# A change to a kernel

A Trainium2 kernel in raw Bass. Each change is traced through the code before it is run; then its result is given, and at the end why.

## The inputs

From the reference program:

~~~python
D_MODEL = 1024
BATCH = 1
SEQ = 1024
DEPTH = 1
CONV_WIDTH = D_MODEL
CONV_K = 3
N_Q_HEADS = 16
N_KV_HEADS = 4
HEAD_DIM = 64
ATTN_WIDTH = N_Q_HEADS * HEAD_DIM
KV_WIDTH = N_KV_HEADS * HEAD_DIM
WINDOW = 128
BLOCK = 128
N_BRANCHES = 2
EPS = 1e-6
NEG_INF = -1e30
IN_SIZES = (CONV_WIDTH, CONV_WIDTH, CONV_WIDTH, CONV_WIDTH,
            ATTN_WIDTH, KV_WIDTH, KV_WIDTH, ATTN_WIDTH,
            N_BRANCHES * D_MODEL)
IN_COLS = sum(IN_SIZES)
SPLIT_POINTS = tuple(int(c) for c in np.cumsum(IN_SIZES)[:-1])
N_MEM = 256
MIX_WIDTH = D_MODEL
POOL_WIDTH = MIX_WIDTH // 2
POOL_GROUPS = 4
POOL_GROUP_DIM = POOL_WIDTH // POOL_GROUPS
POOL_WINDOWS = (2, 4, 8, 16)
GLA_VALUE_WIDTH = MIX_WIDTH - POOL_WIDTH
GLA_KEY_WIDTH = GLA_VALUE_WIDTH // 2
GLA_HEADS = 4
GLA_DK = GLA_KEY_WIDTH // GLA_HEADS
GLA_DV = GLA_VALUE_WIDTH // GLA_HEADS
GLA_GATE_RANK = 16
GLA_GATE_NORMALIZER = 16.0
GLA_CHUNK = 64
OFF_Q = POOL_WIDTH
OFF_K = OFF_Q + GLA_KEY_WIDTH
XATTN_HEADS = 4
def setup_inputs(seed=0):
    out = dict(first_inputs(seed))
    for name, value in second_inputs(seed + 1).items():
        if name != "x":
            out[name + "_2"] = value
    return out
def setup_inputs(seed=0):
    import zlib
    import numpy as np
    out = dict(_drawn_inputs(seed))
    spreads = {}
    factors = {'q_norm_g': 8.0,
     'k_norm_g': 8.0,
     'sinks': 25.643,
     'gate_b': 8.0,
     'gk_b_2': 3.309,
     'gla_norm_w_2': 3.01,
     'norm_xattn_w_2': 8.0,
     'norm_mem_w_2': 7.201,
     'ffn_conv_b_2': 46.766,
     'norm_ffn_w_2': 8.0}
    for name, (base, spread) in spreads.items():
        noise = np.random.default_rng([zlib.crc32(name.encode()), seed]).standard_normal(out[name].shape)
        drawn = base * np.exp(spread * noise) if base else spread * noise
        out[name] = __import__('jax').numpy.asarray(drawn.astype(out[name].dtype))
    for name, factor in factors.items():
        out[name] = (out[name] * factor).astype(out[name].dtype)
    return out
~~~

## The kernel

This version passes the check below. Parts that the changes do not touch are left out, as marked.

~~~python
from contextlib import ExitStack
from itertools import accumulate
import concourse.bass as bass
from concourse import mybir
F32 = mybir.dt.float32
F32R = mybir.dt.float32r
U32 = mybir.dt.uint32
ALU = mybir.AluOpType
ACT = mybir.ActivationFunctionType
AX_X = mybir.AxisListType.X
P = 128
D = 1024
S = 1024
KT = D // P
HALF = 512
# ... lines 16 to 18 left out
V_C, B_C, C_C, Z_C, Q_C, K_C, V_A, Z_A, G_A, G_B = 0, 8, 16, 24, 32, 40, 42, 44, 52, 60
HEADS, KV, DH = 16, 4, 64
MEM = 256
POOL_WINDOWS = (2, 4, 8, 16)
CHUNK = 64
XHEADS, XD = 4, 256
FF = 2816
FF_TILES = FF // P
FF_GROUPS = (8, 8, 6)
Q_TILES = (2, 3, 4, 5, 6, 7, 10, 11)
# ... lines 29 to 36 stand in the diff
UNIT_END = tuple(accumulate(UNIT_STEPS))
def unit_at(step):
    u = next(u for u in range(UNITS) if UNIT_END[u] >= step)
    return u, 2 * (step - UNIT_END[u] + UNIT_STEPS[u]) <= UNIT_STEPS[u]
HALVES_DONE = [unit_at(KT * (m + 1)) for m in range(2 * FILL_IN)]
# ... lines 42 to 48 stand in the diff
T_P = T_WO + 8
T_GL = T_P + 4
T_QK = T_GL + 1
T_V = T_QK + 4
T_R = T_V + 4
T_W2P = T_R + 4
T_WO2 = T_W2P + 8
# ... lines 56 to 103 left out
def hybrid_then_mixer_kernel(nc, x, norm_g, w_in, conv_w, q_norm_g, k_norm_g, sinks, w_conv_out, w_attn_out,
# ... lines 105 to 109 left out
    with ctx:
# ... lines 111 to 117 left out
        A, B, C, DD, E = (base0 + n * BIG for n in range(5))
        WRING = base0 + 5 * BIG
# ... lines 120 to 127 left out
        whi = [at(f"whi{n}", [P, KT, P], F32R, WRING + (2 + n) * wbytes) for n in range(2)]
        wlo = [at(f"wlo{n}", [P, KT, P], F32R, WRING + (4 + n) * wbytes) for n in range(2)]
# ... lines 130 to 166 left out
        TMP = top[0]
# ... lines 168 to 173 left out
        fill = [at(f"filler{n}", [P, S], F32, a) for n, a in enumerate((TMP, TMP + 4 * S, E + 24576, E + 28672))]
# ... lines 175 to 179 left out
        xss, xroot, xinv = (at(name, [P, NB], F32, TMP + 13824 + 32 * n)
                            for n, name in enumerate(("x_square_sums", "x_root", "x_inverse")))
# ... lines 182 to 216 left out
        cbx = [at(f"c_form_term{n}", [P, HALF], F32, a) for n, a in enumerate((TMP + 12352, late - 1536))]
        cu2 = at("conv_u", [P, 2, S + 2], F32, TMP)
        cvb = at("c_form_v", [P, HALF], F32, late - 1536)
        tv = at("conv_result", [P, S], F32, E + 28672)
        zg = at("o_gate", [P, S], F32, TMP + 8224)
# ... lines 222 to 227 left out
        gate = [at(f"gate{n}", [P, S], F32, a) for n, a in enumerate((TMP + 8224, TMP))]
        h1 = at("h1", [P, HALF], F32, TMP + 12352)
        A, B, C, DD, E = C, DD, E, A, B
# ... lines 231 to 262 left out
        rth = [at(f"r_tanh{n}", [P, HALF], F32, at_) for n, at_ in enumerate((TMP + 12 * S, TMP + 8 * S))]
        go = [at(f"go{n}", [P, 4, P], F32, at_)
              for n, at_ in enumerate((TMP + 10 * S, E + 14336, TMP + 8 * S))]
# ... lines 266 to 278 left out
        xroot3, xpos, xneg = (at(name, [P, NB], F32, TMP + 12 * S + 32 * n)
                              for n, name in enumerate(("x3_root", "x3_inverse", "x3_minus_inverse")))
# ... lines 281 to 299 left out
        bx = [at(f"form_term{n}", [P, HALF], F32, a) for n, a in enumerate((TMP + 12352, late - 1536))]
# ... lines 301 to 309 left out
        y = at("y", [P, NB, D], F32, B)
        gfin = at("gfin", [P, D], F32, C)
        ojunk = at("out_squares", [P, NB, P], F32, C + 4 * D)
        HB = NB // 2
        osq = at("out_square_sums", [P, NB, KT], F32, C + 8 * D)
        osum, oroot, oinv = (at(name, [P, NB], F32, C + 8 * D + 1024 + 32 * n)
                             for n, name in enumerate(("out_sum", "out_root", "out_inverse")))
# ... lines 317 to 322 stand in the diff
        s_par = sem("params_loaded")
        s_par2 = sem("later_params_loaded")
        s_x = [sem(f"x_loaded{n}") for n in range(4)]
        s_const = sem("consts_built")
        s_w = [sem(f"weights_loaded{n}") for n in range(2)]
        s_whi = sem("weights_hi")
        s_wlo = sem("weights_lo")
        s_acc = sem("acc_ready")
        s_free = sem("acc_free")
# ... lines 332 to 451 left out
        s_c = sem("form_results")
        s_tap0 = sem("ffn_first_tap")
        s_tap = sem("ffn_conv_done")
# ... lines 455 to 463 left out
        V_BANKS = (4, 5, 4, 5)
        SUM_BANKS = (4, 6)
        ring = list(range(15)) + ["r0", 15, "r1"]
        CONSTS, LATE_CONSTS = 16, 35
        def tiles(w):
            return w.rearrange("(k p) (t n) -> p k t n", p=P, n=P)
        w1 = tiles(w_in[0])
# ... lines 471 to 483 stand in the diff
        vo_spill = nc.dram_tensor("mem_v_out_spill", [P, KT * KT * P], F32).ap()\
            .rearrange("p (f k n) -> p f k n", f=KT, k=KT)
        f_spill = nc.dram_tensor("ffn_spill", [P, FF_TILES * S], F32).ap().rearrange("p (t s) -> p t s", t=FF_TILES)
        LASTP = FORM_PAIRS - 1
        C_LAST = C_PAIRS - 1
        C_PAIR = [16 * ((T_YB + 1 - n) // 2 + 1) for n in range(2)]
        W_PAIR = [16 * ((T_DN + 1 - n) // 2 + 1 + C_PAIRS) for n in range(2)]
        BRAW0, BU0, AS0, AHI0, M0, CP0, R0 = 16, 8, 4 * C_PAIRS, 7 * C_PAIRS, 7 * C_PAIRS + 1, 3 * C_PAIRS, 4 * C_PAIRS
# ... lines 492 to 520 left out
        def _(sp):
            def load(t, slot, src):
                if not isinstance(t, int) or t >= 2:
                    sp.wait_ge(s_wlo, t - 1)
                k = src.shape[1]
                sp.dma_start(wraw[slot][:, 0:k, :], src).then_inc(s_w[slot], 16)
            def loads(t0, n, *srcs):
                m = len(srcs)
                with sp.Fori(0, n // m) as i:
                    for j, (w, c, step) in enumerate(srcs):
                        load(m * i + (t0 + j), (t0 + j) % 2, w[:, :, bass.ds(i * step + c, 1), :]
# ... lines 532 to 536 left out
            load(0, 0, w1[:, :, K_C, :])
            load_x(0)
            load_x(1)
            load(1, 1, w1[:, :, K_C + 1, :])
            load_x(2)
            load_x(3)
            for f in range(KT):
                sp.wait_ge(s_xc, f + 5)
                sp.dma_start(spill_v[:, f, :], xt32[:, f, :]).then_inc(s_spill, 16)
            for t in range(2, T_F):
# ... lines 547 to 557 stand in the diff
            load_conv(0, 0)
            sp.wait_ge(s_wlo, T_YB)
            load_conv(0, 1)
            wa, wc = tiles(w_attn_out[0]), tiles(w_conv_out[0])
            for p in range(C_PAIRS):
                sp.wait_ge(s_as, 4 * p + 4)
                sp.wait_ge(s_alo, 7 * p + 3)
                if p < C_LAST:
                    load_conv(p + 1, 0)
                else:
                    load(T_YB, T_YB % 2, wa[:, :, 0, :])
# ... lines 569 to 571 left out
                else:
                    load(T_YB + 1, (T_YB + 1) % 2, wa[:, :, 1, :])
            for n in range(2, 8):
                load(T_YB + n, (T_YB + n) % 2, wa[:, :, n, :])
# ... lines 576 to 585 left out
            load(T_GL, T_GL % 2, w2g[:, :, 0, :])
# ... lines 587 to 592 left out
            for j in range(len(X_TILES) + KT):
                t = T_XQ + j
                if j < len(X_TILES):
# ... lines 596 to 603 left out
                    else:
                        load(t, t % 2, {"q": wq, "k": wkv, "v": wkv[:, :, KT:, :]}[kind][:, :, n, :])
                else:
# ... lines 607 to 609 left out
                    load(t, t % 2, vo_spill[:, f, :, :])
# ... lines 611 to 624 left out
            def next_pair(p, stored=None, last=False):
                sp.wait_ge(s_as, 4 * p + (AS0 + 4))
                sp.wait_ge(s_alo, 7 * p + (AHI0 + 3))
                if last:
                    load(T_DN, T_DN % 2, wd[:, :, 0, :])
# ... lines 630 to 634 left out
                if last:
                    load(T_DN + 1, (T_DN + 1) % 2, wd[:, :, 1, :])
# ... lines 637 to 640 left out
            for n in range(PLAIN):
                load(T_FF + 2 * n, G0, gate_of(n))
                load(T_FF + 2 * n + 1, G1, gate_of(n + FF_TILES))
# ... lines 644 to 656 left out
            for r, done in enumerate((3, 3, 4, 7)):
# ... lines 658 to 664 left out
            load(T_DN + 2, T_DN % 2, wd[:, :, 2, :])
            store_f(FF_TILES - 1)
            load(T_DN + 3, (T_DN + 1) % 2, wd[:, :, 3, :])
# ... lines 668 to 685 left out
        def _(pool):
            built = Tally(pool, s_const)
            built.link(pool.memset(ident[:, :], 0.0))
            built.link(pool.affine_select(out=ident[:, :], in_=ident[:, :], compare_op=ALU.not_equal, fill=1.0,
# ... lines 690 to 699 left out
            built.link(pool.affine_select(out=mask_rest[:, :], in_=mask_rest[:, :], compare_op=ALU.is_gt, fill=NEG,
                                          base=0, pattern=[[1, 2 * P]], channel_multiplier=-1))
            built.link(pool.affine_select(out=mask_rest[:, :], in_=mask_rest[:, :], compare_op=ALU.is_ge, fill=NEG,
# ... lines 703 to 726 left out
            def store_filler(j):
                pool.wait_ge(s_free, 2 * (T_F + j) + 2)
                pool.dma_start(fill_spill[:, j, :], fill[j % 4][:, :]).then_inc(FILLED[j % 4], 16)
# ... lines 730 to 742 left out
            for u in range(UNITS):
                for m in range(1, 2 * FILL_IN, 2):
# ... lines 745 to 749 left out
                    load_x_again(0)
            load_x_again(1)
            store_filler(FILL_IN)
            store_o(NB - 1)
            load_x_again(2)
            for j in range(FILL_IN + 1, FILLERS):
                store_filler(j)
# ... lines 757 to 771 stand in the diff
                    q, f = 64 * (h % 2), 2 * g + h // 2
                    pool.dma_start(o32[q:q + 64, f:KT:4, :], o_parts[g, :, h:KT:4, :]).then_inc(OB, 16)
            for n in range(4):
                pool.wait_ge(FILLED[n], RING)
            for p in range(C_PAIRS + 1):
# ... lines 777 to 786 stand in the diff
            for f in range(KT):
                pool.dma_start(ycraw[:, f, :], conv_spill[:, f, :]).then_inc(s_conv_back[f], 16)
            for n in range(2, 2 * KT):
                load_gate(n)
            built.link(pool.memset(cmask[:, :], 1.0))
            built.link(pool.affine_select(out=cmask[:, :], in_=cmask[:, :], compare_op=ALU.is_ge, fill=0.0,
                                          base=0, pattern=[[1, P]], channel_multiplier=-1))
            built.link(pool.memset(cmask[0:CHUNK, CHUNK:P], 0.0))
# ... lines 795 to 820 left out
            for j, (kind, n) in enumerate(X_TILES):
# ... lines 822 to 829 left out
        def _(pe):
            def each(sem, base):
                return lambda k, h: None if h else (sem, base + k + 1)
            def dense(t, slot, hi, lo, k_tiles=KT, ready=None, free=None):
                pe.wait_ge(s_wlo, t + 1)
                for h in range(2):
                    pe.wait_ge(s_free, 2 * t + (h - 3 if free is None else free[h]))
                    acc = ps(2 * slot + h)
                    for k in range(k_tiles):
                        if ready is not None and ready(k, h) is not None:
                            pe.wait_ge(*ready(k, h))
                        xh, xl = hi[:, k, h * HALF:(h + 1) * HALF], lo[:, k, h * HALF:(h + 1) * HALF]
                        pe.matmul(acc, whi[slot][:, k, :], xh, start=(k == 0), stop=False)
                        pe.matmul(acc, whi[slot][:, k, :], xl, start=False, stop=False)
                        last = pe.matmul(acc, wlo[slot][:, k, :], xh, start=False, stop=(k == k_tiles - 1))
# ... lines 845 to 854 left out
            def ring_bank(user):
# ... lines 856 to 858 left out
                if at_ >= 4:
# ... lines 860 to 862 left out
                    elif before >= KT:
                        pe.wait_ge(s_xc, before - 3)
                    elif before % 2:
# ... lines 866 to 881 left out
            def key_step(t, n):
# ... lines 883 to 885 left out
                xh, xl = (x[:, k, h * HALF:(h + 1) * HALF] for x in (xhi, xlo))
                pe.matmul(ps(2 * t + h), whi[t][:, k, :], xh, start=(k == 0), stop=False)
                pe.matmul(ps(2 * t + h), whi[t][:, k, :], xl, start=False, stop=False)
                last = pe.matmul(ps(2 * t + h), wlo[t][:, k, :], xh, start=False, stop=(k == KT - 1))
# ... lines 890 to 945 left out
            for t in range(3, T_F):
# ... lines 947 to 985 left out
                for kb in range(2):
                    pe.matmul(ps(3), vst[:, b + kb, g, :], pthi[:, kb, :], start=(kb == 0), stop=False)
                    last = pe.matmul(ps(3), vst[:, b + kb, g, :], ptlo[:, kb, :], start=False, stop=(kb == 1))
                last.then_inc(s_o, 1)
            def filler(first, end):
                for step in range(first, end):
                    m, k = step // KT, step % KT
# ... lines 993 to 1003 stand in the diff
                if u == 2:
                    pe.wait_ge(s_qvar, 2)
                if u >= 2:
                    turn(u - 2)
                if u >= 3:
                    weigh(u - 3)
                filler(UNIT_END[u] - UNIT_STEPS[u], UNIT_END[u])
# ... lines 1011 to 1019 left out
            filler(FILL_IN * FILL_STEPS, (FILL_IN + 1) * FILL_STEPS)
            turn(UNITS - 1)
            weigh(UNITS - 2)
            filler((FILL_IN + 1) * FILL_STEPS, (FILL_IN + 2) * FILL_STEPS)
            weigh(UNITS - 1)
            filler((FILL_IN + 2) * FILL_STEPS, FILLERS * FILL_STEPS)
            pe.wait_ge(s_sf, UNITS)
            pe.wait_ge(s_od, UNITS)
            for n in range(2 * C_PLAIN):
                t = T_X + n
                dense(t, t % 2, xhi, xlo, free=(-2, -1) if n == 0 else (-2, -1) if n == 1 else None)
            def conv_product(a, b, to, p, q, inc=1):
# ... lines 1032 to 1040 left out
                for k in range(CHK):
                    if p == 0 and b == "t4":
                        pe.wait_ge(s_klo, FORM0 + 12 + k + 1)
                    xh, xl = cform_of(b, k)
                    pe.matmul(o, cahi[a][:, k, :], xh, start=(k == 0 and not onto), stop=False, skip_group_check=True)
                    pe.matmul(o, cahi[a][:, k, :], xl, start=False, stop=False, skip_group_check=True)
                    last = pe.matmul(o, calo[a][:, k, :], xh, start=False, stop=(k == CHK - 1), skip_group_check=True)
                last.then_inc(s_m, inc)
            def conv_step(p, q):
# ... lines 1050 to 1059 left out
                else:
                    if p:
                        pe.wait_ge(s_c, 4 * p - 2)
# ... lines 1063 to 1065 left out
                pe.wait_ge(s_c, 4 * p + 1)
                conv_product("s4", "b22", "z", p, q)
            conv_product("a11", "b11", "x", 0, 0)
            for p in range(C_PAIRS):
                conv_step(p, p % 2)
            for n in range(8):
                if n == 1:
                    pe.wait_ge(s_c, 4 * C_LAST + 2)
# ... lines 1074 to 1088 left out
            for h in range(2):
                pe.wait_ge(s_free, 2 * T_GL + (h - 3))
                for k in range(KT):
                    for n, x in enumerate((x2hi, x2lo)):
                        last = pe.matmul(ps(2 * slot + h)[0:32, :], whi[slot][:, k, 0:32],
# ... lines 1094 to 1122 left out
            def last_r_steps(h, steps):
                t, slot = T_W2P - 1, (T_W2P - 1) % 2
                for k in steps:
                    xh, xl = (x[:, k, h * HALF:(h + 1) * HALF] for x in (x2hi, x2lo))
                    pe.matmul(ps(2 * slot + h), whi[slot][:, k, :], xh, start=(k == 0), stop=False)
                    pe.matmul(ps(2 * slot + h), whi[slot][:, k, :], xl, start=False, stop=False)
                    last = pe.matmul(ps(2 * slot + h), wlo[slot][:, k, :], xh, start=False, stop=(k == KT - 1))
# ... lines 1130 to 1190 left out
            def part(t, h, acc, hi, lo, sem, value, steps=range(4)):
                slot = t % 2
                pe.wait_ge(s_wlo, t + 1)
                for k in steps:
                    pe.wait_ge(sem, value if value else k + 1)
                    xh, xl = hi[:, k, h * HALF:(h + 1) * HALF], lo[:, k, h * HALF:(h + 1) * HALF]
                    pe.matmul(acc, whi[slot][:, k, :], xh, start=(k == 0), stop=False)
                    pe.matmul(acc, whi[slot][:, k, :], xl, start=False, stop=False)
                    last = pe.matmul(acc, wlo[slot][:, k, :], xh, start=False, stop=(k == 3))
# ... lines 1200 to 1249 left out
            def mem_tile(t, slot):
# ... lines 1251 to 1253 left out
                for k in range(KT):
                    pe.matmul(acc, whi[slot][:, k, :], mthi[:, k, :], start=(k == 0), stop=False)
                    pe.matmul(acc, whi[slot][:, k, :], mtlo[:, k, :], start=False, stop=False)
                    last = pe.matmul(acc, wlo[slot][:, k, :], mthi[:, k, :], start=False, stop=(k == KT - 1))
                last.then_inc(s_acc, 2)
            def mem_v_out(t, slot, n):
# ... lines 1260 to 1262 left out
                for a in range(2):
                    pe.wait_ge(s_free, 2 * t + (a - 3))
                    for k in range(2):
                        vh, vl = (w[:, 2 * h + k, a * P:(a + 1) * P] for w in (mvhi, mvlo))
                        wh, wl = (w[slot][:, 4 * k:4 * k + 4, :].rearrange("p b n -> p (b n)") for w in (whi, wlo))
# ... lines 1268 to 1271 left out
            def x_tile(j):
# ... lines 1273 to 1276 left out
                elif kind == "o":
# ... lines 1278 to 1322 left out
            def first_out(h):
# ... lines 1324 to 1326 left out
                for k in range(KT):
                    if k == 6:
                        pe.wait_ge(s_x_pt_lo, 14 + 2 * h)
                    xh, xl = xphi[:, k, h * HALF:(h + 1) * HALF], xplo[:, k, h * HALF:(h + 1) * HALF]
                    pe.matmul(ps(2 * slot + h), whi[slot][:, k, :], xh, start=(k == 0), stop=False)
                    pe.matmul(ps(2 * slot + h), whi[slot][:, k, :], xl, start=False, stop=False)
                    last = pe.matmul(ps(2 * slot + h), wlo[slot][:, k, :], xh, start=False, stop=(k == KT - 1))
# ... lines 1334 to 1354 left out
            def form_product(a, b, to, p, q, inc=1):
# ... lines 1356 to 1361 left out
                for k in range(HK):
                    if first and b == "t4":
                        pe.wait_ge(s_xlo, 36 + k + 1)
                    xh, xl = form_of(b, k)
                    pe.matmul(o, ahi[a][:, k, :], xh, start=(k == 0 and not onto), stop=False, skip_group_check=True)
                    pe.matmul(o, ahi[a][:, k, :], xl, start=False, stop=False, skip_group_check=True)
                    last = pe.matmul(o, alo[a][:, k, :], xh, start=False, stop=(k == HK - 1), skip_group_check=True)
                last.then_inc(s_m, inc)
            def form_step(p, q, first=False, last=False):
# ... lines 1371 to 1379 left out
                else:
                    if not first:
                        pe.wait_ge(s_c, 4 * p + (R0 - 2))
# ... lines 1383 to 1385 left out
                pe.wait_ge(s_c, 4 * p + (R0 + 1))
# ... lines 1387 to 1394 left out
            def down_tile(t, slot, n0):
                pe.wait_ge(s_wlo, t + 1)
                for h in range(2):
                    pe.wait_ge(s_free, 2 * t + (h - 3))
                    for k in range(8):
                        pe.wait_ge(s_ffn_lo, n0 + k + 1)
                        xh, xl = fhi[n0 + k][:, h * HALF:(h + 1) * HALF], flo[n0 + k][:, h * HALF:(h + 1) * HALF]
                        pe.matmul(ps(2 * slot + h), whi[slot][:, k, :], xh, start=(k == 0), stop=False)
                        pe.matmul(ps(2 * slot + h), whi[slot][:, k, :], xl, start=False, stop=False)
                        last = pe.matmul(ps(2 * slot + h), wlo[slot][:, k, :], xh, start=False, stop=(k == 7))
                    last.then_inc(s_acc, 1)
            def first_down_tile():
                slot = T_DN % 2
                pe.wait_ge(s_wlo, T_DN + 1)
                for ks in (range(0, 6), range(6, 8)):
                    for h in range(2):
                        for k in ks:
                            pe.wait_ge(s_ffn_lo, k + 1)
                            xh, xl = fhi[k][:, h * HALF:(h + 1) * HALF], flo[k][:, h * HALF:(h + 1) * HALF]
                            pe.matmul(ps(2 * slot + h), whi[slot][:, k, :], xh, start=(k == 0), stop=False)
                            pe.matmul(ps(2 * slot + h), whi[slot][:, k, :], xl, start=False, stop=False)
                            last = pe.matmul(ps(2 * slot + h), wlo[slot][:, k, :], xh, start=False, stop=(k == 7))
# ... lines 1417 to 1438 left out
            def last_steps(n):
                t, h, slot = T_LAST + n, n // KT, (T_LAST + n) % 2
                for k in range(FF_GROUPS[-1]):
# ... lines 1442 to 1444 left out
                    xh, xl = fhi[m][:, h * HALF:(h + 1) * HALF], flo[m][:, h * HALF:(h + 1) * HALF]
                    pe.matmul(ps(2 * slot + h), whi[slot][:, k, :], xh, start=(k == 0), stop=False)
                    pe.matmul(ps(2 * slot + h), whi[slot][:, k, :], xl, start=False, stop=False)
                    last = pe.matmul(ps(2 * slot + h), wlo[slot][:, k, :], xh, start=False,
# ... lines 1449 to 1458 left out
        def _(act):
            def split(t, slot):
                pairs = (C_PAIRS if t >= T_YB else 0) + (FORM_PAIRS if t >= T_DN else 0)
# ... lines 1462 to 1465 left out
                act.activation(whi[slot][:, 0:n, 0:m], wraw[slot][:, 0:n, 0:m], ACT.Copy).then_inc(s_whi, 1)
            def split_at(i, m, t0):
                slot = t0 % 2
                act.wait_ge(s_w[slot], i * (8 * m) + 16 * (t0 // 2 + 1 + C_PAIRS))
                act.wait_ge(s_acc, i * (2 * m) + 2 * (t0 - 1))
                act.activation(whi[slot][:, :, :], wraw[slot][:, :, :], ACT.Copy).then_inc(s_whi, 1)
# ... lines 1472 to 1568 left out
            for t in range(2, T_F):
# ... lines 1570 to 1572 left out
                if t + 2 <= T_F:
# ... lines 1574 to 1626 left out
            def splits_due(u, early):
                for j, (v, first) in enumerate(SPLITS_DUE):
                    if first == early and v + (not early) == u:
                        split(T_F + j + 2, (T_F + j) % 2)
            for u in range(UNITS):
                if u == 0:
                    split(T_F + 1, (T_F + 1) % 2)
# ... lines 1634 to 1646 left out
            t = T_F + FILL_IN
# ... lines 1648 to 1656 left out
            for n in range(3, FILLERS - FILL_IN + 1):
# ... lines 1658 to 1675 left out
            def c_weight_hi(name, p):
# ... lines 1677 to 1695 left out
                elif name == "a11":
                    act.wait_ge(s_m, 1 if p == 1 else 7 * p - 8)
                elif name in ("a12", "a22", "s4"):
                    act.wait_ge(s_m, 7 * p + {"a12": -3, "a22": 0, "s4": 1}[name])
                act.activation(cahi[name][:, :, :], src, ACT.Copy).then_inc(s_ahi, 1)
            def conv_tap(b):
                act.wait_ge(s_tap, 4 * b + 1)
                if b:
                    act.wait_ge(s_conv_stored, 16 * b)
                else:
                    act.wait_ge(FILLED[3], RING)
                c = PCOL["conv_w"] + b
                act.activation(tv[:, :], cu2[:, 0, 0:S], ACT.Copy, scale=pcol[:, c:c + 1]).then_inc(s_tap0, 1)
            def z_silu(b):
                if b:
                    act.wait_ge(s_c, 8 * b)
                else:
                    act.wait_ge(s_free, 2 * (T_X + 3))
                act.activation(cu2[:, 0, 2:2 + S], cu2[:, 0, 2:2 + S], ACT.Silu).then_inc(s_silu, 1)
            def after(n):
                if n % 2:
                    z_silu(n // 2)
                else:
                    conv_tap(n // 2)
            def o_silu(n):
                act.wait_ge(ZB, 16 * (n + 1))
                act.activation(zg[:, :], zg[:, :], ACT.Silu).then_inc(s_zs, 1)
            def o_hi(n):
                act.activation(ohi[:, n, :], o32[:, n, :], ACT.Copy).then_inc(s_zhi, 1)
            def c_y_begin(p, q):
# ... lines 1726 to 1730 left out
                if p >= 2:
                    act.wait_ge(s_c, 4 * p - 6)
                act.activation(ps(CBANKS[q]["y"]), ps(CBANKS[q]["x"]), ACT.Copy).then_inc(s_cp, 1)
            def c_copy_v(p, q):
                act.wait_ge(s_m, 7 * p + (2 if p == C_LAST else 3))
                if p:
                    act.wait_ge(s_c, 4 * p - 1)
# ... lines 1738 to 1752 stand in the diff
                    act.wait_ge(s_og, KT)
                    o_hi(0)
                    o_hi(1)
                    c_copy_u3(p, q)
                    split(T_YB, T_YB % 2)
                    for n in range(2, KT):
                        o_hi(n)
# ... lines 1760 to 1781 left out
            after(0)
            c_weight_hi("a11", 0)
            c_weight_hi("s1", 0)
            after(1)
            c_weight_hi("a12", 0)
            c_weight_hi("s2", 0)
            c_y_begin(0, 0)
            act.wait_ge(s_acc, 2 * T_YB)
            for k in range(CHK):
                c_form_hi("t4", k, 3)
            c_weight_hi("s3", 0)
            c_copy_v(0, 0)
# ... lines 1794 to 1800 stand in the diff
                act.activation(gate[n % 2][:, :], gate[n % 2][:, :], ACT.Tanh, scale=0.5, bias=hgb[:, c:c + 1])\
                    .then_inc(s_gt, 1)
            for n in range(KT):
                gate_tanh(n)
                split(T_YB + n + 2, (T_YB + n) % 2)
                act.wait_ge(s_conv_back[n], BACK[n] + 16)
                act.activation(ychi[:, n, :], ycraw[:, n, :], ACT.Copy).then_inc(s_chi, 1)
# ... lines 1808 to 2058 left out
            def weight_hi(name, p, free=None):
# ... lines 2060 to 2080 left out
                elif name == "a11":
                    act.wait_ge(s_m, M0 + 1 if isinstance(p, int) and p == 1 else 7 * p + (M0 - 8))
                elif name in ("a12", "a22", "s4"):
# ... lines 2084 to 2111 left out
            def silu(n, conv):
                act.wait_ge(s_tap, 2 * n + (TAP0 + conv))
# ... lines 2114 to 2135 left out
            def y_begin(p, q):
                act.wait_ge(s_m, M0 + 1 if isinstance(p, int) and p == 0 else 7 * p + (M0 - 1))
                if not isinstance(p, int) or p >= 2:
                    act.wait_ge(s_c, 4 * p + (R0 - 6))
                act.activation(ps(FORM_BANKS[q]["y"]), ps(FORM_BANKS[q]["x"]), ACT.Copy).then_inc(s_cp, 1)
            def copy_v(p, q, last=False):
                act.wait_ge(s_m, 7 * p + (M0 + (2 if last else 3)))
                if not isinstance(p, int) or p:
                    act.wait_ge(s_c, 4 * p + (R0 - 1))
                act.activation(vb[:, :], ps(FORM_BANKS[q]["y"]), ACT.Copy).then_inc(s_cp, 1)
            def copy_u3(p, q, last=False):
                act.wait_ge(s_m, 7 * p + (M0 + (4 if last else 5)))
                act.wait_ge(s_tap, 2 * p + (TAP0 + 2 * PLAIN - (0 if isinstance(p, int) and p == 0 else 1)))
# ... lines 2149 to 2154 left out
            def taps_of(p):
                act.wait_ge(s_c, 4 * p + (R0 + 4))
# ... lines 2157 to 2245 left out
        def _(dve):
            order = Tally(dve, s_dve)
            def split(t, slot):
                dve.wait_ge(s_whi, t + 1)
                n = 4 if isinstance(t, int) and T_W2P <= t < T_XQ else KT
                if isinstance(t, int) and t == T_GL:
                    dve.tensor_tensor(whi[slot][:, :, 16:32], wraw[slot][:, :, 0:16],
                                      whi[slot][:, :, 0:16].bitcast(F32), ALU.subtract).then_inc(s_wlo, 1)
                    return
                dve.tensor_tensor(wlo[slot][:, 0:n, :], wraw[slot][:, 0:n, :], whi[slot][:, 0:n, :].bitcast(F32),
                                  ALU.subtract).then_inc(s_wlo, 1)
            def evac(t, h, slot, dst, parts=(0, P), bank_at=None):
                dve.wait_ge(s_acc, 2 * t + (h + 1))
                lo, hi = parts
                acc = ps(2 * slot + h if bank_at is None else bank_at)
                ins = dve.tensor_tensor(dst, acc[lo:hi, :], R[lo:hi, h * HALF:(h + 1) * HALF], ALU.mult)
                return ins
# ... lines 2263 to 2328 left out
            def q_evac(n, h):
                t, i, q, j = Q_TILES[n], n // 4, 64 * (n % 4 // 2), n % 2
                dve.wait_ge(s_qsq, 2 * n + h + 1)
                for s in range(2):
                    ins = evac(t, h, t % 2, q32[q:q + 64, i, 2 * j + s, h * HALF:(h + 1) * HALF], (64 * s, 64 * s + 64))
# ... lines 2334 to 2370 left out
            for t in range(2, T_F):
                for h in range(2):
                    if t in Q_TILES:
                        q_evac(Q_TILES.index(t), h)
                    else:
                        evac(t, h, t % 2, vraw[:, t - V_TILES[0], h * HALF:(h + 1) * HALF]).then_inc(s_free, 1)
                if t + 2 <= T_F:
# ... lines 2378 to 2435 left out
                                             ALU.mult)
                last.then_inc(s_p, 1)
            def turned_lo(u):
                dve.wait_ge(s_pthi, u + 1)
                dve.tensor_tensor(ptlo[:, :, :], bank[3][:, :, :], pthi[:, :, :].bitcast(F32), ALU.subtract)\
                    .then_inc(s_ptlo, 1)
            def filler_out(m):
# ... lines 2443 to 2449 stand in the diff
                        split(T_F + j + 2, (T_F + j) % 2)
            def halves_due(u, early):
                for m, due in enumerate(HALVES_DONE):
                    if due == (u, early):
                        filler_out(m)
            dve.wait_ge(s_vt, 4)
            for u in range(UNITS):
                if u == 0:
                    split(T_F + 1, (T_F + 1) % 2)
# ... lines 2459 to 2476 left out
            t = T_F + FILL_IN
# ... lines 2478 to 2487 left out
            for h in range(2):
                filler_out(2 * FILL_IN + h)
            split(t + 2, t % 2)
            sum_o(UNITS - 1)
            for n in range(1, FILLERS - FILL_IN - 1):
                for h in range(2):
                    filler_out(2 * (FILL_IN + n) + h)
# ... lines 2495 to 2503 left out
            def c_forms(k):
# ... lines 2505 to 2507 left out
                if k == 2:
                    dve.wait_ge(FILLED[2], RING)
# ... lines 2510 to 2569 left out
            def conv_evac(n, h):
                t = T_X + n
                evac(t, h, t % 2, cu2[:, n % 2, 2 + h * HALF:2 + (h + 1) * HALF]).then_inc(s_free, 1)
            def pair_ready(n):
                if n < C_PLAIN:
                    dve.wait_ge(s_free, 2 * (T_X + 2 * n) + 4)
                else:
                    dve.wait_ge(s_c, 4 * (n - C_PLAIN) + 4)
            def after_first(n):
                pair_ready(n)
                if n % 2:
                    dve.wait_ge(s_tap, 2 * n)
                    dve.tensor_tensor(tv[:, :], tv[:, :], cu2[:, 1, 2:2 + S], ALU.mult).then_inc(s_tap, 1)
                else:
                    dve.tensor_tensor(cu2[:, 0, 2:2 + S], cu2[:, 0, 2:2 + S], cu2[:, 1, 2:2 + S], ALU.mult)\
                        .then_inc(s_tap, 1)
            def after_second(n):
                b = n // 2
                if n % 2:
                    dve.wait_ge(s_silu, b + 1)
                    dve.wait_ge(s_tap, 2 * n + 1)
                    dve.tensor_tensor(tv[:, :], tv[:, :], cu2[:, 0, 2:2 + S], ALU.mult).then_inc(s_tap, 1)
                    return
                c = PCOL["conv_w"] + b
                dve.wait_ge(s_tap0, b + 1)
                order.link(dve.scalar_tensor_tensor(out=tv[:, :], in0=cu2[:, 0, 1:1 + S], scalar=pcol[:, c + 8:c + 9],
                                                    in1=tv[:, :], op0=ALU.mult, op1=ALU.add))
                dve.scalar_tensor_tensor(out=tv[:, :], in0=cu2[:, 0, 2:2 + S], scalar=pcol[:, c + 16:c + 17],
                                         in1=tv[:, :], op0=ALU.mult, op1=ALU.add).then_inc(s_tap, 1)
            def c12(p, q):
                dve.wait_ge(s_m, 7 * p + 8)
                dve.tensor_tensor(cu2[:, 0, 2 + HALF:2 + S], ps(CBANKS[q]["z"]), cvb[:, :], ALU.add).then_inc(s_c, 1)
            def normed_hi(p):
                dve.wait_ge(s_c, 4 * p + 3)
                u = cu2[:, :, 2 + HALF:2 + S]
                dve.tensor_tensor(u, u, R[:, HALF:S].rearrange("p (a n) -> p a n", a=1).broadcast_to([P, 2, HALF]),
                                  ALU.mult).then_inc(s_c, 1)
            def c22(p, q):
                dve.wait_ge(s_cp, 3 * p + 3)
                u = cu2[:, 1, 2 + HALF:2 + S]
# ... lines 2610 to 2616 stand in the diff
            def o_gate(n):
                if n == 0:
                    dve.wait_ge(OB, 16 * KT)
                dve.wait_ge(s_zs, n + 1)
                dve.tensor_tensor(o32[:, n, :], o32[:, n, :], zg[:, :], ALU.mult).then_inc(s_og, 1)
            def o_lo(n):
                dve.wait_ge(s_zhi, n + 1)
                dve.tensor_tensor(olo[:, n, :], o32[:, n, :], ohi[:, n, :].bitcast(F32), ALU.subtract)\
                    .then_inc(s_zlo, 1)
            def conv_step(p, q):
                n, last = p + C_PLAIN - 1, p == C_LAST
                if p:
                    c12(p - 1, 1 - q)
                    normed_hi(p - 1)
# ... lines 2631 to 2640 stand in the diff
                    c22(p, q)
                    split(T_YB, T_YB % 2)
                    o_lo(2)
                    c11_c21(p, q)
                    for m in range(3, KT):
                        o_lo(m)
                    split(T_YB + 1, (T_YB + 1) % 2)
# ... lines 2648 to 2661 left out
            for h in range(2):
                filler_out(2 * (FILLERS - 1) + h)
            split(T_X + 1, (T_X + 1) % 2)
            c_forms(1)
            for n in range(2):
                dve.wait_ge(FILLED[n], RING)
            order.link(dve.memset(cu2[:, :, 0:2], 0.0))
# ... lines 2669 to 2675 left out
            after_first(0)
            c_forms(3)
            after_second(0)
            dve.wait_ge(s_tap, 2)
# ... lines 2680 to 2689 left out
            c_weight_lo("a12", 0)
            c_weight_sum("s3", 0)
            for k in range(CHK):
                c_form_lo("t4", k, 12 + k + 1)
            c_weight_lo("s3", 0)
            c_weight_lo("a22", 0)
            for p in range(C_PAIRS):
# ... lines 2697 to 2704 stand in the diff
                dve.wait_ge(s_acc, 2 * t + h + 1)
                dve.scalar_tensor_tensor(out=h1[:, :], in0=gate[n % 2][:, h * HALF:(h + 1) * HALF], scalar=1.0,
                                         in1=ps(2 * (t % 2) + h), op0=ALU.add, op1=ALU.mult).then_inc(s_free, 1)
                dve.wait_ge(s_free, 2 * t + h + 1)
                m = merged[:, n % KT, h * HALF:(h + 1) * HALF]
                if n < KT:
                    order.link(dve.tensor_scalar(m, h1[:, :], 0.5, None, ALU.mult))
# ... lines 2712 to 2756 left out
            for g, w in enumerate(POOL_WINDOWS):
                t, slot = T_P + g, (T_P + g) % 2
                for h in range(2):
                    evac(t, h, slot, pool32[:, g, h * HALF:(h + 1) * HALF]).then_inc(s_free, 1)
# ... lines 2761 to 2775 left out
            for h in range(2):
                evac(T_GL, h, T_GL % 2, glow[:, h * HALF:(h + 1) * HALF], (0, 32)).then_inc(s_free, 1)
            split(T_GL + 2, T_GL % 2)
            def put(n, dst):
                for h in range(2):
                    evac(n, h, n % 2, dst[:, h * HALF:(h + 1) * HALF]).then_inc(s_free, 1)
# ... lines 2782 to 2851 left out
            evac(T_W2P - 1, 0, (T_W2P - 1) % 2, r32[:, 3, 0:HALF]).then_inc(s_free, 1)
# ... lines 2853 to 2921 left out
            evac(T_W2P - 1, 1, (T_W2P - 1) % 2, r32[:, 3, HALF:S]).then_inc(s_free, 1)
# ... lines 2923 to 3117 left out
            def taps(n, u, dst, c, m):
# ... lines 3119 to 3122 left out
                dve.scalar_tensor_tensor(out=dst[:, :], in0=u[:, 2:2 + S], scalar=col[2], in1=dst[:, :],
                                         op0=ALU.mult, op1=ALU.add).then_inc(s_tap, 1)
            def product(n):
                dve.wait_ge(s_silu, n + (SILU0 + 1))
                dve.wait_ge(s_tap, 2 * n + (TAP0 + 2))
                dve.tensor_tensor(yv[:, :], yv[:, :], yg[:, :], ALU.mult).then_inc(s_ffn_prod, 1)
            for n in range(PLAIN):
                t = T_FF + 2 * n
                if n:
                    dve.wait_ge(s_tap, 2 * n + (TAP0 - 1))
                for h in range(2):
                    evac(t, h, G0, ug[:, 2 + h * HALF:2 + (h + 1) * HALF]).then_inc(s_free, 1)
# ... lines 3135 to 3143 left out
                if n + 1 == PLAIN:
# ... lines 3145 to 3149 left out
                    dve.wait_ge(s_tap, 2 * n + TAP0)
                    for h in range(2):
                        evac(t + 1, h, G1, uv[:, 2 + h * HALF:2 + (h + 1) * HALF]).then_inc(s_free, 1)
                else:
                    if n:
                        dve.wait_ge(s_tap, 2 * n + TAP0)
                    for h in range(2):
                        evac(t + 1, h, G1, uv[:, 2 + h * HALF:2 + (h + 1) * HALF]).then_inc(s_free, 1)
# ... lines 3158 to 3163 left out
            def c12(p, q):
                dve.wait_ge(s_m, 7 * p + (M0 + 8))
                hi = slice(2 + HALF, 2 + S)
                dve.tensor_tensor(ug[:, hi], ps(FORM_BANKS[q]["z"]), vb[:, :], ALU.add).then_inc(s_c, 1)
            def normed_hi(p):
                dve.wait_ge(s_c, 4 * p + (R0 + 3))
                u = u2[:, :, 2 + HALF:2 + S]
                dve.tensor_tensor(u, u, R[:, HALF:S].rearrange("p (a n) -> p a n", a=1).broadcast_to([P, 2, HALF]),
                                  ALU.mult).then_inc(s_c, 1)
            def c22(p, q):
                dve.wait_ge(s_cp, 3 * p + (CP0 + 3))
                u = uv[:, 2 + HALF:2 + S]
                dve.tensor_tensor(u, ps(FORM_BANKS[q]["z"]), u, ALU.add).then_inc(s_c, 1)
            def c11_c21(p, q):
                dve.wait_ge(s_m, 7 * p + (M0 + 7))
                dve.wait_ge(s_tap, 2 * p + (TAP0 + 2 * PLAIN))
                dve.tensor_tensor(u2[:, :, 2:2 + HALF], bank[FORM_BANKS[q]["x"] // 2][:, :, :],
                                  R[:, 0:HALF].rearrange("p (a n) -> p a n", a=1).broadcast_to([P, 2, HALF]),
                                  ALU.mult).then_inc(s_c, 1)
# ... lines 3183 to 3315 left out
def kernel(**inputs):
# ... lines 3317 to 3322 left out
    for name in _INS:
        a = _np.ascontiguousarray(inputs[name])
        arrays[f"in_{name}_dram"] = a
        args.append(nc.dram_tensor(f"in_{name}_dram", a.shape, _mybir.dt.from_np(a.dtype), kind="ExternalInput").ap())
    for i, (shape, dtype) in enumerate(_OUTS):
        dt = _mybir.dt.from_np(_np.dtype(dtype))
        args.append(nc.dram_tensor(f"out_{i}_dram", shape, dt, kind="ExternalOutput").ap())
# ... lines 3330 to 3332 left out
~~~

## The check

Each version is built for the chip and then run in the instruction-level simulator with its race detector on. The run must end, and the outputs must be finite and agree with the reference within bounds. A version can fail by a data race, a semaphore race, a deadlock, NaN or inf, wrong values, a read of memory that it has not written, or a refusal by the build. The simulator fills memory that was never written with NaN and refuses most reads of bytes that still belong to an earlier tile. The race detector takes semaphore waits and drains, with what follows from them, as order. Queue order serves between TensorE's matmuls and transposes, except in the row-tile case below; on another engine it does not order a compute instruction's write after an earlier compute instruction's read, whatever the distance. It also counts as data races, when nothing orders them, two engines on one PSUM bank and 32-partition quadrant, reads included; two matmuls from different row tiles of one tiling mode into one bank and quadrant; and two Pool instructions in which different Q7 cores both read or both write the same 16 partitions, the cores being counted from each operand's start partition. A wait on an engine's compute instruction covers its earlier compute instructions. Most reads of SBUF or PSUM bytes last written under another tensor's name are refused, padding included.

## Change 1, to the kernel above

~~~diff
--- before.py
+++ after.py
@@ -29,8 +29,10 @@
 SUMS_BEHIND = (4, 4, 5, 6, 8, 9, 11, 12)
 V_TILES = (8, 9)
 T_F = 12
-FILLERS = 24
-FILL_IN = 20
+FILL_TILES = [Z_A + n for n in range(8)] + [G_B + n for n in range(6)] + [G_A + n for n in range(6)]
+EXTRA_PAIRS = ((G_B + 6, G_B + 7), (G_A + 6, G_A + 7))
+FILLERS = len(FILL_TILES)
+FILL_IN = 18
 FILL_STEPS = 2 * KT
 UNITS = 4 * NB
 UNIT_STEPS = tuple((FILL_IN * FILL_STEPS * (u + 1)) // UNITS - (FILL_IN * FILL_STEPS * u) // UNITS for u in range(UNITS))
@@ -42,7 +44,8 @@
 SPLITS_DUE = [unit_at(FILL_STEPS * j) for j in range(1, FILL_IN)]
 T_X = T_F + FILLERS
 C_PLAIN = 2
-C_PAIRS = 2 * KT - C_PLAIN
+CONV_PAIRS = 2 * KT - C_PLAIN
+C_PAIRS = CONV_PAIRS + len(EXTRA_PAIRS)
 T_YB = T_X + 2 * C_PLAIN
 T_YA = T_YB + 8
 T_WO = T_YA + 8
@@ -317,6 +320,8 @@
         def by_half(a):
             return a.rearrange("p (m q) n -> p q m n", q=2)
         bank = [ctx.enter_context(nc.psum_tensor(f"bank{n}", [P, 2, HALF], F32)) for n in range(4)]
+        def fill_bank(m):
+            return (m - 2 * FILLERS) % 3
         def ps(n):
             return bank[n // 2][:, n % 2, :]
         s_par1 = sem("first_params_loaded")
@@ -471,13 +476,15 @@
         spill = nc.dram_tensor("x_spill", [P, KT * S], F32).ap()
         spill_v = spill.rearrange("p (k s) -> p k s", k=KT)
         conv_spill = nc.dram_tensor("conv_spill", [P, KT * S], F32).ap().rearrange("p (k s) -> p k s", k=KT)
-        fill_spill = nc.dram_tensor("filler_spill", [P, FILLERS * S], F32).ap()\
-            .rearrange("p (t s) -> p t s", t=FILLERS)
+        SPILLED = FILLERS + 2 * len(EXTRA_PAIRS)
+        spilled_at = {c: n for n, c in enumerate(FILL_TILES + [c for pair in EXTRA_PAIRS for c in pair])}
+        fill_spill = nc.dram_tensor("filler_spill", [P, SPILLED * S], F32).ap()\
+            .rearrange("p (t s) -> p t s", t=SPILLED)
         o_spill = nc.dram_tensor("o_spill", [D, S], F32).ap()
         o_parts = o_spill.rearrange("(g d n) s -> g d n s", g=2, d=DH)
         FILLED, XR, OB, ZB, OS = s_conv_back[0:4], *s_conv_back[4:8]
         RING = 16 * FILLERS // 4
-        BACK = (RING, RING, RING, RING, 16 * 3, 16 * KT, 16 * KT, 32 * KT)
+        BACK = (RING + 16, RING + 16, RING, RING, 16 * 3, 16 * KT, 16 * KT, 32 * KT)
         GATES, VO0 = s_vo_stored, 16 * KT
         FORM0 = 4
         CBANKS = ({"x": 0, "y": 1, "z": 6}, {"x": 2, "y": 3, "z": 4})
@@ -547,11 +554,14 @@
                 c = Q_C + Q_TILES.index(t) if t in Q_TILES else V_A + t - V_TILES[0]
                 load(t, t % 2, w1[:, :, c, :])
             for j in range(FILLERS):
-                load(T_F + j, (T_F + j) % 2, w1[:, :, (G_B, Z_A, G_A)[j % 3] + j // 3, :])
+                load(T_F + j, (T_F + j) % 2, w1[:, :, FILL_TILES[j], :])
             for n, c in enumerate((V_C, C_C, Z_C, B_C)):
                 load(T_X + n, (T_X + n) % 2, w1[:, :, c, :])
             def load_conv(p, n):
-                c = ((V_C, C_C), (Z_C, B_C))[p % 2][n] + 1 + p // 2
+                if p < CONV_PAIRS:
+                    c = ((V_C, C_C), (Z_C, B_C))[p % 2][n] + 1 + p // 2
+                else:
+                    c = EXTRA_PAIRS[p - CONV_PAIRS][n]
                 slot = C1 if n else C0
                 sp.dma_start(wraw[slot][:, :, :], w1[:, :, c, :]).then_inc(s_w[slot], 16)
             sp.wait_ge(s_wlo, T_YB - 1)
@@ -757,15 +767,19 @@
             def load_z(n):
                 if n:
                     pool.wait_ge(s_og, n)
-                pool.dma_start(zg[:, :], fill_spill[:, 3 * n + 1, :]).then_inc(ZB, 16)
+                pool.dma_start(zg[:, :], fill_spill[:, spilled_at[Z_A + n], :]).then_inc(ZB, 16)
             def store_conv(b):
                 pool.wait_ge(s_tap, 4 * b + 4)
                 pool.dma_start(conv_spill[:, b, :], tv[:, :]).then_inc(s_conv_stored, 16)
             def load_gate(n):
                 if n >= 2:
                     pool.wait_ge(s_free, 2 * (T_YB + n - 2) + 2)
-                i, j = n % KT, 2 if n >= KT else 0
-                pool.dma_start(gate[n % 2][:, :], fill_spill[:, 3 * i + j, :]).then_inc(GATES[n % 2], 16)
+                j = spilled_at[(G_A if n >= KT else G_B) + n % KT]
+                pool.dma_start(gate[n % 2][:, :], fill_spill[:, j, :]).then_inc(GATES[n % 2], 16)
+            def store_extra(e):
+                pool.wait_ge(s_c, 4 * (CONV_PAIRS + e) + 4)
+                pool.dma_start(fill_spill[:, FILLERS + 2 * e:FILLERS + 2 * e + 2, :], cu2[:, :, 2:2 + S])\
+                    .then_inc(FILLED[e], 16)
             pool.wait_ge(s_braw, 16)
             for g in range(2):
                 for h in range(4):
@@ -777,10 +791,14 @@
                 if p == C_PAIRS:
                     pool.wait_ge(s_og, KT)
                     load_gate(0)
-                if p % 2 == 0:
+                if p > CONV_PAIRS:
+                    store_extra(p - CONV_PAIRS - 1)
+                elif p % 2 == 0:
                     store_conv(p // 2)
                 if 2 <= p < 2 + KT:
                     load_z(p - 2)
+            for e in range(len(EXTRA_PAIRS)):
+                pool.wait_ge(FILLED[e], RING + 16)
             load_gate(1)
             pool.wait_ge(s_m, 7 * C_PAIRS + 1)
             pool.wait_ge(s_conv_stored, 16 * KT)
@@ -993,11 +1011,11 @@
                     t, slot, h = T_F + m // 2, (T_F + m // 2) % 2, m % 2
                     if k == 0:
                         pe.wait_ge(s_wlo, t + 1)
-                        pe.wait_ge(s_free, 2 * T_F + m - 2)
+                        pe.wait_ge(s_free, 2 * T_F + m - (2 if m else 1))
                     xh, xl = (x[:, k, h * HALF:(h + 1) * HALF] for x in (xhi, xlo))
-                    pe.matmul(ps(m % 3), whi[slot][:, k, :], xh, start=(k == 0), stop=False)
-                    pe.matmul(ps(m % 3), whi[slot][:, k, :], xl, start=False, stop=False)
-                    last = pe.matmul(ps(m % 3), wlo[slot][:, k, :], xh, start=False, stop=(k == KT - 1))
+                    pe.matmul(ps(fill_bank(m)), whi[slot][:, k, :], xh, start=(k == 0), stop=False)
+                    pe.matmul(ps(fill_bank(m)), whi[slot][:, k, :], xl, start=False, stop=False)
+                    last = pe.matmul(ps(fill_bank(m)), wlo[slot][:, k, :], xh, start=False, stop=(k == KT - 1))
                     if k == KT - 1:
                         last.then_inc(s_acc, 1)
             for u in range(UNITS):
@@ -1738,15 +1756,19 @@
                 act.activation(cvb[:, :], ps(CBANKS[q]["y"]), ACT.Copy).then_inc(s_cp, 1)
             def c_copy_u3(p, q):
                 act.wait_ge(s_m, 7 * p + (4 if p == C_LAST else 5))
-                act.wait_ge(s_tap, 2 * p + 2 * C_PLAIN - 1)
+                if p > CONV_PAIRS:
+                    act.wait_ge(FILLED[p - CONV_PAIRS - 1], RING + 16)
+                else:
+                    act.wait_ge(s_tap, 2 * p + 2 * C_PLAIN - 1)
                 act.activation(cu2[:, 1, 2 + HALF:2 + S], ps(CBANKS[q]["y"]), ACT.Copy).then_inc(s_cp, 1)
             def conv_step(p, q):
                 last = p == C_LAST
                 c_weight_hi("s4", p)
                 if not last:
                     c_weight_hi("a11", p + 1)
+                if 0 < p <= CONV_PAIRS:
+                    after(p + C_PLAIN - 1)
                 if p:
-                    after(p + C_PLAIN - 1)
                     c_copy_v(p, q)
                 if last:
                     act.wait_ge(s_m, 7 * p + 3)
@@ -1794,7 +1816,6 @@
             c_weight_hi("a22", 0)
             for p in range(C_PAIRS):
                 conv_step(p, p % 2)
-            after(2 * KT - 1)
             def gate_tanh(n):
                 act.wait_ge(GATES[n % 2], 16 * (n // 2 + 1))
                 c = n + 8 if n < KT else n - KT
@@ -2443,7 +2464,7 @@
                 j, h = m // 2, m % 2
                 if j >= 4 and h == 0:
                     dve.wait_ge(FILLED[j % 4], 16 * (j // 4))
-                evac(T_F + j, h, 0, fill[j % 4][:, h * HALF:(h + 1) * HALF], bank_at=m % 3).then_inc(s_free, 1)
+                evac(T_F + j, h, 0, fill[j % 4][:, h * HALF:(h + 1) * HALF], bank_at=fill_bank(m)).then_inc(s_free, 1)
             def splits_due(u, early):
                 for j, (v, first) in enumerate(SPLITS_DUE):
                     if first == early and v + (not early) == u:
@@ -2610,7 +2631,10 @@
                 dve.tensor_tensor(u, ps(CBANKS[q]["z"]), u, ALU.add).then_inc(s_c, 1)
             def c11_c21(p, q):
                 dve.wait_ge(s_m, 7 * p + 7)
-                dve.wait_ge(s_tap, 2 * p + 2 * C_PLAIN)
+                if p > CONV_PAIRS:
+                    dve.wait_ge(FILLED[p - CONV_PAIRS - 1], RING + 16)
+                else:
+                    dve.wait_ge(s_tap, 2 * p + 2 * C_PLAIN)
                 dve.tensor_tensor(cu2[:, :, 2:2 + HALF], bank[CBANKS[q]["x"] // 2][:, :, :],
                                   R[:, 0:HALF].rearrange("p (a n) -> p a n", a=1).broadcast_to([P, 2, HALF]),
                                   ALU.mult).then_inc(s_c, 1)
@@ -2631,10 +2655,12 @@
                 c_weight_lo("s4", p)
                 if not last:
                     c_weight_lo("a11", p + 1)
-                after_first(n)
+                if p <= CONV_PAIRS:
+                    after_first(n)
                 if not last:
                     c_weight_sum("s1", p + 1)
-                after_second(n)
+                if p <= CONV_PAIRS:
+                    after_second(n)
                 if last:
                     o_lo(0)
                     o_lo(1)
@@ -2697,8 +2723,6 @@
                 conv_step(p, p % 2)
             c12(C_LAST, C_LAST % 2)
             normed_hi(C_LAST)
-            after_first(2 * KT - 1)
-            after_second(2 * KT - 1)
             def merge(n, h):
                 t = T_YB + n
                 dve.wait_ge(s_gt, n + 1)
~~~

### Trace

**Step 1. The hunks, in order.**
- Constants: `FILL_TILES` has 8+6+6 = 20 columns, `FILLERS` 24→20, `FILL_IN` 20→18.
- `CONV_PAIRS` = 14 and `C_PAIRS` 14→16; with `FILLERS` 24→20, T_X is 36→32 and T_YB 40→36.
- `fill_bank(m)` rotates filler PSUM banks 0 to 2.
- `fill_spill` is indexed through `spilled_at`; `BACK[0:2]` rises to `RING + 16`.
- SP: `FILL_TILES[j]`, and `load_conv` gains the extra columns.
- Pool: `load_z`, `load_gate`, new `store_extra`, the changed pair loop, two new waits.
- PE filler: wait for m = 0, banks.
- ACT: `c_copy_u3` waits, `after` placement, trailing `after` removed.
- DVE: filler bank, `c11_c21` wait, guards on `after_first`/`after_second`, trailing pair removed.

**Step 2. Filler tiles at the tail.** The loops shrink; is any tile or split lost? The last fillers are j = 18 (m = 36, 37) and j = 19 (m = 38, 39). PE issues j = 18 and j = 19 in its first two tail calls; `filler((FILL_IN + 2) * FILL_STEPS, FILLERS * FILL_STEPS)` is 320 to 320, empty. DVE evacuates 36 and 37, then `range(1, FILLERS - FILL_IN - 1)` is empty, then `2 * (FILLERS - 1) + h` gives 38 and 39. Every half appears once.

For splits, t = 30 and `split(t + 2, t % 2)` is tile 32 = T_X, then `split(T_X + 1, ...)` is 33. `SPLITS_DUE` has 17 entries, giving tiles 14 to 30. ACT's `range(3, 3)` is empty; old n = 3, 4 ended at tile 36, the old T_X. Tile 31 lies in left-out lines, which use t = T_F + FILL_IN. The sequence fits. The body of the emptied DVE loop is partly left out, but `c_forms` is defined only after it.

**Step 3. Does the tail cycle?** m = 38 waits `s_free` 24+38-2 = 60, which filler 35 gives; m = 39 waits 61, given by `filler_out(36)`. Both precede `sum_o(UNITS - 1)` on DVE. PE then runs `weigh(UNITS - 1)` with no further filler. T_X's weights need `s_acc` 62, reached after m = 37. No wait points forward.

**Step 4. PSUM banks.** (m-40)%3 gives m=0→2, 1→0, 2→1, 3→2; m=37→0, 38→1, 39→2. Bank 2 was last used by tile 11 half 0, in slot 1. Its evacuation brings `s_free` to 23, and m = 0 now waits 24-1 = 23. m = 1 takes bank 0, freed at 21, and waits 23. m = 2 takes bank 1, freed at 22, and waits 24. m = 3 takes bank 2, freed by filler 0 at 25, and waits 25.

ACT might still be reading bank 2 for the squares of tile 11; `dve.wait_ge(s_qsq, 2 * n + h + 1)` stands before that evacuation, so the read is covered. The `s_free` increment of `q_evac` itself is on a left-out line.

At the end, T_X uses banks 0 and 1 with waits 62 and 63, the frees of m = 37 and 38. T_X+1 starts in bank 2 with wait 64, the free of m = 39. Bank 3 is covered by `pe.wait_ge(s_od, UNITS)`. The rotation meets its hand-over exactly, and the Trainium skill's page on PSUM asks for this guard by bank and quadrant.

**Step 5. Weight counts.** Before T_YB = 36 each slot has 18 loads. `C_PAIR` is 16*19 for n = 0 and n = 1, which is the first pair. T_YB's count adds `C_PAIRS`, and each pair loads once per slot. p = 13 loads Z_C+7 and B_C+7; p = 14 takes `EXTRA_PAIRS[0]`, p = 15 `EXTRA_PAIRS[1]`. All later T values move by 4, so slot parities hold; C_LAST goes 13→15, also odd, so its banks keep their parity.

**Step 6. The former trailing tap, n = 15.** On DVE, n = p + 1; at p = 14 `after_first(15)` waits `s_c` 56, which `normed_hi(13)` gave just above it. ACT at p = 14 calls `after(15)` = `z_silu(7)`, waiting `s_c` 56. `after_second(15)` waits `s_silu` 8 and `s_tap` 31 and brings `s_tap` to 32. Pool's p = 14 is `store_conv(7)`, waiting 32. At p = 15 none of these runs. So the removed blocks have their work inside step 14, once. Later FFN waits use `TAP0`, whose definition is left out; the count itself still ends at 32.

**Step 7. `cu2` in the extra pairs.** Does p = 14 overwrite live data? `c_copy_u3(14)` waits `s_tap` 31, after the multiply that reads `cu2[:, 1]`; `c11_c21(14)` waits 32. `c12(14)` follows on DVE after that wait. Closed.

For p = 15: `store_extra(0)` waits `s_c` 4*14+4 = 60, that is `normed_hi(14)`, issued at the start of DVE's step 15. It adds 16 to FILLED[0], 80→96. ACT's `c_copy_u3(15)` and DVE's `c11_c21(15)` wait 96. `c22(15)` comes before `c11_c21` but waits `s_cp` 48, after ACT's copy, which itself waited 96. `c12(15)` follows. No cycle: the store needs only step 15's first two DVE results, and Pool at p = 15 has no other wait.

**Step 8. Release of `cu2` to the gates.** `gate[1]` sits at TMP, over `cu2`. `load_gate(1)` follows `pool.wait_ge(FILLED[e], RING + 16)` for both e; `store_extra(1)` itself waits `s_c` 64, all DVE writes. `load_gate(0)` goes to TMP+8224, past `cu2`'s end at TMP+8208, after `s_og` KT. The skill's DMA page says only the full completion count proves landing, and that is what is waited for.

**Step 9. Spill indices.** `store_extra(0)` writes 20:22, `store_extra(1)` 22:24. `spilled_at` puts G_B+6, G_B+7 at 20, 21 and G_A+6, G_A+7 at 22, 23. `load_conv(p, 0)` feeds row 0 and n = 1 row 1, as with Z and B: `z_silu` works on `cu2[:, 0]`, and B multiplies from row 1. Both rows are scaled by R, as fillers are. Z_A sits at 0 to 7. Shapes are [128, 2, 1024] on both sides. Gates 6, 7, 14 and 15 are read after both completion waits.

**Step 10. Reused semaphores.** FILLED[0:2] are `s_conv_back[0:2]`. Waits for 80 on Pool and DVE precede `s_c` 60, so the extra increment cannot meet them. The later load brings 96→112 = BACK+16, after Pool's wait and `s_m` 113, which follows ACT's wait on 96. FILLED[2] and [3] keep 80 and 96. `zg` and `tv` keep their earlier guards; `conv_tap(0)` waits FILLED[3] 80, five stores.

**Step 11. Remaining counts.** R0 = 64, M0 = 113, CP0 = 48 and AHI0 = 112 all come from `C_PAIRS`; p = 15 ends at `s_c` 64 and `s_m` 113. The o activations wait for `s_m` 7p+3 of the last pair, so they move with it.

**Step 12. Weighing.** No printed line shows a fault. The riskiest access is pair 15's overwrite of `cu2` while `store_extra(0)` reads it; `act.wait_ge(FILLED[p - CONV_PAIRS - 1], RING + 16)` closes it, with the same wait in `c11_c21`. What stays open lies in left-out lines (`TAP0`, pair-dependent conditions), where a stale count would most likely hang. The forecast is a pass.

Verdict before the run: it passes the check (chance of passing: 85 in 100).

### Result

The version passed the check. It also gave the right result on a Trainium2 chip.

## Why change 1 passed

A near version failed with a data race:

~~~text
PsumBankConflict: PSUM bank conflict (core 0): DVE READ(bank0) and the earlier PE WRITE(bank0) both use PSUM bank 0, partitions 0-31, and nothing orders them: the earlier instruction is PE instruction #2342 and engine DVE is only synchronized with PE instructions through #2318.
Prior Instruction I-4269 :  PE Matmult out=[dt.float32@bank0_set:[[1024, 128], [1, 512]]] in=[dt.float32r@xhi_92_set+7168:[[8192, 128], [1, 512]], dt.float32r@wlo0_53_set+896:[[1024, 128], [1, 128]]] start_tensor_calc=False stop_tensor_calc=True tile_size=(128, 128) tile_position=(0, 0)  update:S[acc_ready]++1
[cut]
~~~

From that version to this one:

~~~diff
--- before.py
+++ after.py
@@ -321,4 +321,6 @@
             return a.rearrange("p (m q) n -> p q m n", q=2)
         bank = [ctx.enter_context(nc.psum_tensor(f"bank{n}", [P, 2, HALF], F32)) for n in range(4)]
+        def fill_bank(m):
+            return (m - 2 * FILLERS) % 3
         def ps(n):
             return bank[n // 2][:, n % 2, :]
@@ -1010,9 +1012,9 @@
                     if k == 0:
                         pe.wait_ge(s_wlo, t + 1)
-                        pe.wait_ge(s_free, 2 * T_F + m - 2)
+                        pe.wait_ge(s_free, 2 * T_F + m - (2 if m else 1))
                     xh, xl = (x[:, k, h * HALF:(h + 1) * HALF] for x in (xhi, xlo))
-                    pe.matmul(ps(m % 3), whi[slot][:, k, :], xh, start=(k == 0), stop=False)
-                    pe.matmul(ps(m % 3), whi[slot][:, k, :], xl, start=False, stop=False)
-                    last = pe.matmul(ps(m % 3), wlo[slot][:, k, :], xh, start=False, stop=(k == KT - 1))
+                    pe.matmul(ps(fill_bank(m)), whi[slot][:, k, :], xh, start=(k == 0), stop=False)
+                    pe.matmul(ps(fill_bank(m)), whi[slot][:, k, :], xl, start=False, stop=False)
+                    last = pe.matmul(ps(fill_bank(m)), wlo[slot][:, k, :], xh, start=False, stop=(k == KT - 1))
                     if k == KT - 1:
                         last.then_inc(s_acc, 1)
@@ -2463,5 +2465,5 @@
                 if j >= 4 and h == 0:
                     dve.wait_ge(FILLED[j % 4], 16 * (j // 4))
-                evac(T_F + j, h, 0, fill[j % 4][:, h * HALF:(h + 1) * HALF], bank_at=m % 3).then_inc(s_free, 1)
+                evac(T_F + j, h, 0, fill[j % 4][:, h * HALF:(h + 1) * HALF], bank_at=fill_bank(m)).then_inc(s_free, 1)
             def splits_due(u, early):
                 for j, (v, first) in enumerate(SPLITS_DUE):
~~~

The change could most easily have broken at the filler-to-conv hand-over. With `FILLERS` 20 there are 40 halves, no longer a multiple of three, while `dense` for T_X = 32 takes banks 0 and 1 with waits on `s_free` of 62 and 63. Those are the frees of halves 37 and 38.

`return (m - 2 * FILLERS) % 3` puts halves 37, 38 and 39 in banks 0, 1 and 2. T_X then meets freed banks, and tile 33's first half takes bank 2 after 64. At the start, half 0 lands in bank 2, used by tile 11's first half, so `(2 if m else 1)` raises its wait from 22 to 23.

The near version used `m % 3`, which puts half 39 in bank 0, freed only at 64; T_X waits 62. The message's matmul reads `xhi` at 7168 (k = 7, first half) with `wlo0` and updates `acc_ready`: likely T_X's first half. The DVE read is likely half 39's evacuation. 2342 minus 2318 is 24, one half's matmuls (8 × 3).

The check's rule on two engines in one bank and quadrant decides; the PSUM page gives the same hazard. In the kernel before the change, 48 halves made `m % 3` meet the hand-over.

The trace in hindsight. The forecast was right. Step 4 decided it: its banks and waits recount correctly (half 39 in bank 2, T_X waits 62 and 63, tile 33 waits 64, half 0 waits 23). Step 12 ranks the `cu2` overwrite as the riskiest access; the near run shows the bank hand-over failing, while the `cu2` waits were not tested by a failing run.

Steps 2, 3, 6 and 11 lean partly on left-out lines: tile 31's split, T_X's weight wait, `TAP0`, and the `s_m` total. The pass settles these doubts for the simulator, and the right result on the chip shows no hang there.

To carry over. When a rotation over PSUM banks changes length, recompute which bank its last halves hold against the next user's banks and `s_free` waits, and which bank its first half takes over.
